# A change to a kernel

A Trainium2 kernel in Tile. Each change is traced through the code before it is run; then its result is given, and at the end why.

## The inputs

From the reference program:

~~~python
D_MODEL = 2048
BATCH = 1
SEQ = 256
DEPTH = 2
HGRN_DK = 128
HGRN_DV = 128
HGRN_HEADS = D_MODEL // (2 * HGRN_DV)
GDN_DK = 128
GDN_DV = 128
GDN_HEADS = D_MODEL // (2 * GDN_DV)
CONV_W = 4
CHUNK = 64
HGRN_KW = HGRN_HEADS * HGRN_DK
HGRN_VW = HGRN_HEADS * HGRN_DV
GDN_KW = GDN_HEADS * GDN_DK
GDN_VW = GDN_HEADS * GDN_DV
MIX_W = HGRN_VW + GDN_VW
IN_SPLITS = (HGRN_KW, HGRN_KW, HGRN_VW, HGRN_VW, GDN_KW, GDN_KW, GDN_VW, GDN_HEADS, GDN_HEADS, GDN_VW)
IN_W = sum(IN_SPLITS)
SB_HEADS = 16
SB_DH = D_MODEL // SB_HEADS
Q_BLOCK = 128
D_FF = 4 * D_MODEL
EPS = 1e-6
N_A_LAYERS = (DEPTH + 1) // 2
N_C_LAYERS = DEPTH // 2
kernel_name = "hgrn2_gdn_stickbreaking_hybrid"
_drawn_inputs = setup_inputs
def setup_inputs(seed: int = 0) -> dict:
    key = jax.random.key(seed)
    ks = jax.random.split(key, 20)
    def dense(k, shape, fan_in):
        return jax.random.normal(k, shape, jnp.float32) * (fan_in ** -0.5)
    def gain(k, shape):
        return 1.0 + 0.02 * jax.random.normal(k, shape, jnp.float32)
    dt = jnp.exp(jax.random.uniform(ks[5], (N_A_LAYERS, GDN_HEADS), jnp.float32,
                                    minval=float(np.log(1e-3)), maxval=float(np.log(1e-1))))
    return {
        "x": jax.random.normal(ks[0], (BATCH, SEQ, D_MODEL), jnp.float32),
        "mix_norm": gain(ks[1], (DEPTH, D_MODEL)),
        "a_w_in": dense(ks[2], (N_A_LAYERS, D_MODEL, IN_W), D_MODEL),
        "a_conv_w": dense(ks[3], (N_A_LAYERS, CONV_W, 2 * GDN_KW + GDN_VW), CONV_W),
        "a_a_log": jnp.log(jax.random.uniform(ks[4], (N_A_LAYERS, GDN_HEADS), jnp.float32,
                                              minval=1.0, maxval=16.0)),
        "a_dt_bias": dt + jnp.log(-jnp.expm1(-dt)),
        "a_lb_logits": 0.1 * jax.random.normal(ks[6], (N_A_LAYERS + 1, HGRN_KW), jnp.float32),
        "a_hgrn_norm": gain(ks[7], (N_A_LAYERS, HGRN_DV)),
        "a_gdn_norm": gain(ks[8], (N_A_LAYERS, GDN_DV)),
        "a_w_out": dense(ks[9], (N_A_LAYERS, MIX_W, D_MODEL), MIX_W),
        "c_w_qkv": dense(ks[10], (N_C_LAYERS, D_MODEL, 3 * SB_HEADS * SB_DH), D_MODEL),
        "c_w_o": dense(ks[11], (N_C_LAYERS, SB_HEADS * SB_DH, D_MODEL), SB_HEADS * SB_DH),
        "mlp_norm": gain(ks[12], (DEPTH, D_MODEL)),
        "mlp_w1": dense(ks[13], (DEPTH, D_MODEL, D_FF), D_MODEL),
        "mlp_w2": dense(ks[14], (DEPTH, D_FF, D_MODEL), D_FF),
        "final_norm": gain(ks[15], (D_MODEL,)),
    }
def setup_inputs(seed=0):
    import zlib
    import numpy as np
    out = dict(_drawn_inputs(seed))
    spreads = {}
    factors = {'mix_norm': 2.675,
     'a_lb_logits': 8.0,
     'a_hgrn_norm': 22.601,
     'a_gdn_norm': 22.859,
     'final_norm': 7.595,
     'mlp_norm': 8.0}
    for name, (base, spread) in spreads.items():
        noise = np.random.default_rng([zlib.crc32(name.encode()), seed]).standard_normal(out[name].shape)
        drawn = base * np.exp(spread * noise) if base else spread * noise
        out[name] = __import__('jax').numpy.asarray(drawn.astype(out[name].dtype))
    for name, factor in factors.items():
        out[name] = (out[name] * factor).astype(out[name].dtype)
    return out
~~~

## The kernel

This version passes the check below.

~~~python
from contextlib import ExitStack
import numpy as np
import concourse.bass as bass
import concourse.tile as tile
from concourse import mybir
from concourse._compat import with_exitstack
F32 = mybir.dt.float32
F32R = mybir.dt.float32r
U32 = mybir.dt.uint32
AF = mybir.ActivationFunctionType
ALU = mybir.AluOpType
PSUM = bass.MemoryType.PSUM
P = 128
T = 256
D = 2048
KT = D // P
KB = 8
NH = 8
CH = 4
EPS = 1e-6
LEVELS = 7
AHEAD = 3
SLOT = 4
C_ID, C_GT, C_LE, C_NT, C_MASK = 0, 1, 2, 3, 4
N_CST = 4 + LEVELS
G_MIX0, G_MLP0, G_MIX1, G_MLP1, G_FIN = (16 * i for i in range(5))
G_CONV = 80
G_LB0 = G_CONV + 96
G_LB1 = G_LB0 + 8
G_HN = G_LB1 + 8
G_GN = G_HN + 1
G_AL = G_GN + 1
G_DT = G_AL + 1
N_PRM = G_DT + 1
N_GDN = 3 * NH
N_HGR = 3 * NH
N_GATE = 2 * NH
@with_exitstack
def trunk_kernel(ctx, tc, xT, w_in, w_ab, w_out, w_qkv, w_o, w1, w2, prm_d, cst_d, outT):
    nc = tc.nc
    V, S, G, PE = nc.vector, nc.scalar, nc.gpsimd, nc.tensor
    S.preload_act_table_set("natural_log_exp_and_others")
    ctx.enter_context(tc.manual_schedule(engines={PE.engine}))
    const = ctx.enter_context(tc.tile_pool(name="const", bufs=1))
    keep = ctx.enter_context(tc.tile_pool(name="keep", bufs=1))
    wp = ctx.enter_context(tc.tile_pool(name="wp", bufs=4))
    ps_m = ctx.enter_context(tc.tile_pool(name="ps_m", bufs=3, space=PSUM))
    ps_x = ctx.enter_context(tc.tile_pool(name="ps_x", bufs=5, space=PSUM))
    small = ctx.enter_context(tc.tile_pool(name="small", bufs=2))
    def mm(out, lhsT, rhs, start=True, stop=True):
        return PE.matmul(out, lhsT, rhs, start=start, stop=stop)
    prm = const.tile([P, N_PRM], F32, name="prm")
    nc.scalar.dma_start(prm[:], prm_d)
    X = keep.tile([P, KT, T], F32, tag="X", name="x_in")
    for i in range(8):
        (nc.scalar, nc.gpsimd)[i % 2].dma_start(X[:, 2 * i : 2 * i + 2, :],
                                                xT[2 * i : 2 * i + 2].rearrange("k p t -> p k t"))
    cst = const.tile([P, N_CST, P], F32, name="cst")
    nc.gpsimd.dma_start(cst[:], cst_d)
    ident, gt_m, le_m, nt_m = (cst[:, i, :] for i in range(4))
    ones_d = const.tile([P, P], F32, name="ones_d")
    G.memset(ones_d[:], 1.0 / D)
    ones_h = const.tile([P, P], F32, name="ones_h")
    G.memset(ones_h[:], 1.0 / P)
    ones = const.tile([P, P], F32, name="ones")
    G.memset(ones[:], 1.0)
    nones = const.tile([P, P], F32, name="nones")
    G.memset(nones[:], -1.0)
    reset = const.tile([P, T], F32, name="reset")
    G.memset(reset[:], 1.0)
    for i in range(4):
        G.memset(reset[:, 64 * i : 64 * i + 1], 0.0)
    eps = const.tile([P, 1], F32, name="eps")
    G.memset(eps[:], EPS)
    one = const.tile([P, 1], F32, name="one")
    G.memset(one[:], 1.0)
    stream = []
    def unit(u):
        for b in range(KT // KB):
            stream.append(u[b])
    for i in range(3):
        unit(w_in[i])
    unit(w_ab)
    for i in range(3, N_GDN + N_HGR + N_GATE):
        unit(w_in[i])
    for i in range(KT):
        unit(w_out[i])
    def mlp_units(layer):
        for c in range(CH):
            for j in range(KT):
                unit(w1[layer, c, j])
            for j in range(KT):
                unit(w2[layer, c, j])
    mlp_units(0)
    for i in range(48):
        unit(w_qkv[i])
    for i in range(KT):
        unit(w_o[i])
    mlp_units(1)
    ready = []
    state = {"split": 0, "used": 0}
    def split_weights(src):
        cols = src.shape[1] // KB
        raw = wp.tile([P, KB, P], F32, tag="raw", name="raw")[:, :, :cols]
        nc.sync.dma_start(raw[:], src.rearrange("p (k c) -> p k c", k=KB))
        hi = wp.tile([P, KB, P], F32R, tag="hi", name="whi")[:, :, :cols]
        S.copy(hi[:], raw[:])
        lo = wp.tile([P, KB, P], F32R, tag="lo", name="wlo")[:, :, :cols]
        V.tensor_tensor(out=lo[:], in0=raw[:], in1=hi[:].bitcast(F32), op=ALU.subtract)
        return hi, lo
    def next_weights():
        while state["split"] < len(stream) and state["split"] <= state["used"] + AHEAD:
            ready.append(split_weights(stream[state["split"]]))
            state["split"] += 1
        state["used"] += 1
        return ready.pop(0)
    chains = []
    def chain(gen):
        chains.append([1, gen])
    def tick():
        for c in list(chains):
            c[0] -= 1
            if c[0] <= 0:
                try:
                    c[0] = next(c[1])
                except StopIteration:
                    chains.remove(c)
    def drain(ok=lambda: not chains):
        while not ok():
            tick()
    def project(ps, a):
        ahi, alo, have = a
        for b in range(KT // KB):
            hi, lo = next_weights()
            for j in range(KB):
                k = b * KB + j
                drain(lambda: k in have)
                mm(ps, hi[:, j, :], ahi[:, k, :], k == 0, False)
                mm(ps, hi[:, j, :], alo[:, k, :], False, False)
                mm(ps, lo[:, j, :], ahi[:, k, :], False, k == KT - 1)
                if j % SLOT == SLOT - 1:
                    tick()
    def pm(name):
        return ps_m.tile([P, 2, T], F32, tag="pm", name=name)
    def px(name):
        return ps_x.tile([P, 512], F32, tag="px", name=name)
    def new_h():
        hi = keep.tile([P, KT, T], F32R, tag="hhi", name="hhi")
        lo = keep.tile([P, KT, T], F32R, tag="hlo", name="hlo")
        return hi, lo, set()
    def new_o():
        hi = keep.tile([P, KT, T], F32R, tag="ohi", name="ohi")
        lo = keep.tile([P, KT, T], F32R, tag="olo", name="olo")
        return hi, lo, set()
    def halves(o, at, n, src):
        S.copy(o[0][:, at : at + n, :], src)
        V.tensor_tensor(out=o[1][:, at : at + n, :], in0=src, in1=o[0][:, at : at + n, :].bitcast(F32), op=ALU.subtract)
        o[2].update(range(at, at + n))
    def normed(j, h, gain):
        hi, lo, have = h
        g = prm[:, gain + j : gain + j + 1]
        S.mul(hi[:, j, :], X[:, j, :], g)
        V.scalar_tensor_tensor(out=lo[:, j, :], in0=X[:, j, :], scalar=g, in1=hi[:, j, :].bitcast(F32),
                               op0=ALU.mult, op1=ALU.subtract)
        have.add(j)
    def squares(j, acc, eng):
        sq = small.tile([P, T], F32, tag="sq", name="sq")
        S.activation(sq[:], X[:, j, :], AF.Square)
        if j == 0:
            eng.tensor_copy(acc[:], sq[:])
        else:
            eng.tensor_tensor(out=acc[:], in0=acc[:], in1=sq[:], op=ALU.add)
    class Scale:
        def __init__(self, eng, col=False):
            self.eng, self.acc = eng, small.tile([P, T], F32, tag="acc", name="acc", bufs=1)
            self.want_col, self.ready = col, False
        def finish(self, wait=1):
            self.row = small.tile([P, T], F32, tag="R", name="R", bufs=2)
            if self.want_col:
                self.col = small.tile([P, 2], F32, tag="rcol", name="rcol", bufs=1)
            yield wait
            ps = px("ps_rms")
            mm(ps[:, :T], ones_d[:], self.acc[:])
            v = small.tile([P, T], F32, tag="rms_v", name="rms_v", bufs=1)
            S.activation(v[:], ps[:, :T], AF.Identity, bias=eps[:])
            y = small.tile([P, T], F32, tag="rms_y", name="rms_y", bufs=1)
            S.activation(y[:], v[:], AF.Ln)
            S.activation(y[:], y[:], AF.Exp, scale=-0.5)
            a = small.tile([P, T], F32, tag="rms_a", name="rms_a", bufs=1)
            V.tensor_tensor(out=a[:], in0=y[:], in1=y[:], op=ALU.mult)
            V.scalar_tensor_tensor(out=a[:], in0=v[:], scalar=-0.5, in1=a[:], op0=ALU.mult, op1=ALU.mult)
            V.scalar_tensor_tensor(out=self.row[:], in0=a[:], scalar=1.5, in1=y[:], op0=ALU.add, op1=ALU.mult)
            self.ready = True
            if self.want_col:
                yield 3
                ps = px("ps_rcol")
                for i in range(2):
                    PE.transpose(ps[:, i * P : (i + 1) * P], self.row[:, i * P : (i + 1) * P], ident)
                V.tensor_copy(self.col[:], ps[:, : 2 * P].rearrange("p (i c) -> p i c", i=2)[:, :, 0])
        def wait(self):
            drain(lambda: self.ready)
            return self.row
    def both(R):
        return R[:, None, :].to_broadcast([P, 2, T])
    def log_sigmoid(out, x, t):
        S.activation(t, x, AF.Abs)
        S.activation(t, t, AF.Exp, scale=-1.0)
        S.activation(t, t, AF.Ln, bias=one[: t.shape[0]])
        V.scalar_tensor_tensor(out=out, in0=x, scalar=0.0, in1=t, op0=ALU.min, op1=ALU.subtract)
    h = new_h()
    scale = Scale(V, col=True)
    for j in range(KT):
        normed(j, h, G_MIX0)
    for j in range(KT):
        squares(j, scale.acc, V)
    chain(scale.finish(6))
    lb = const.tile([P, NH], F32, name="lb")
    oml = const.tile([P, NH], F32, name="oml")
    lbt = const.tile([P, 3, NH], F32, name="lbt")
    def lower_bounds():
        l0, l1 = prm[:, G_LB0 : G_LB0 + NH], prm[:, G_LB1 : G_LB1 + NH]
        V.tensor_tensor(out=lbt[:, 2, :], in0=l0, in1=l1, op=ALU.max)
        V.tensor_tensor(out=lbt[:, 0, :], in0=l0, in1=lbt[:, 2, :], op=ALU.subtract)
        V.tensor_tensor(out=lbt[:, 1, :], in0=l1, in1=lbt[:, 2, :], op=ALU.subtract)
        S.activation(lbt[:, 0:2, :], lbt[:, 0:2, :], AF.Exp)
        V.tensor_tensor(out=lbt[:, 2, :], in0=lbt[:, 0, :], in1=lbt[:, 1, :], op=ALU.add)
        V.reciprocal(lbt[:, 2, :], lbt[:, 2, :])
        V.tensor_tensor(out=lb[:], in0=lbt[:, 0, :], in1=lbt[:, 2, :], op=ALU.mult)
        V.tensor_scalar(out=oml[:], in0=lb[:], scalar1=-1.0, scalar2=1.0, op0=ALU.mult, op1=ALU.add)
    AB = 40
    with tc.tile_pool(name="mix", bufs=2) as mix:
        on = None
        heads_done = set()
        def big(tag):
            return mix.tile([P, 3, T + 3], F32, tag=tag, name=tag, bufs=1 if tag == "c" else 2)
        def flat(tag):
            return mix.tile([P, T], F32, tag=tag, name=tag)
        def pair(tag):
            return mix.tile([P, 2, P], F32, tag=tag, name=tag)
        gtok = mix.tile([P, 2, AB], F32, name="gtok", bufs=1)
        nbeta = mix.tile([P, 2, NH], F32, name="nbeta", bufs=1)
        dec0 = mix.tile([P, NH], F32, name="dec0", bufs=1)
        nega = mix.tile([NH, 1], F32, name="nega", bufs=1)
        def decays(pab, R):
            ab, abt, gb = (big(n)[:AB, 0, :T] for n in "zcy")
            V.tensor_tensor(out=ab[:], in0=pab[:AB, 0, :], in1=R[:AB, :], op=ALU.mult)
            V.tensor_scalar(out=ab[0:8, :], in0=ab[0:8, :], scalar1=prm[0:8, G_DT : G_DT + 1], scalar2=None, op0=ALU.add)
            S.activation(nega[:], prm[0:8, G_AL : G_AL + 1], AF.Exp)
            log_sigmoid(gb[:], ab[:], abt[:])
            S.activation(gb[32:AB, :], gb[32:AB, :], AF.Exp)
            V.scalar_tensor_tensor(out=gb[0:8, :], in0=ab[0:8, :], scalar=0.0, in1=abt[0:8, :], op0=ALU.max, op1=ALU.add)
            V.tensor_scalar(out=gb[0:8, :], in0=gb[0:8, :], scalar1=nega[:], scalar2=-1.0, op0=ALU.mult, op1=ALU.mult)
            yield 4
            pgt = px("pgt")
            for i in range(2):
                PE.transpose(pgt[:, i * 64 : i * 64 + AB], gb[:, i * P : (i + 1) * P], ident[:AB, :AB])
            V.tensor_copy(gtok[:], pgt[:, :128].rearrange("p (i c) -> p i c", i=2)[:, :, :AB])
            V.tensor_scalar(out=nbeta[:], in0=gtok[:, :, 32:AB], scalar1=-1.0, scalar2=None, op0=ALU.mult)
            yield 1
            pdec = px("pdec")
            mm(pdec[:, 0:8], gt_m, gtok[:, 0, 0:8])
            S.activation(dec0[:], pdec[:, 0:8], AF.Exp)
        def head_norm(po, w, dst):
            sq = mix.tile([P, T], F32, tag="hn_sq", name="hn_sq")
            S.activation(sq[:], po, AF.Square)
            yield 1
            ps = px("ps_hn")
            mm(ps[:, :T], ones_h[:], sq[:])
            S.activation(sq[:], ps[:, :T], AF.Ln, bias=eps[:])
            S.activation(sq[:], sq[:], AF.Exp, scale=-0.5)
            V.scalar_tensor_tensor(out=dst, in0=po, scalar=w, in1=sq[:], op0=ALU.mult, op1=ALU.mult)
        def halfwise(a, hs):
            return a[:].rearrange("p i (n m) -> p (i n) m", m=2 * hs)
        def gdn_head(hd, p0, p1, R):
            z = big("z")
            G.memset(z[:, :, 0:3], 0.0)
            V.tensor_tensor(out=z[:, 0:2, 3:], in0=p0[:], in1=both(R), op=ALU.mult)
            V.tensor_tensor(out=z[:, 2, 3:], in0=p1[:, 0, :], in1=R[:], op=ALU.mult)
            c = big("c")[:, :, :T]
            for i in range(3):
                w = G_CONV + 4 * (8 * i + hd)
                S.mul(c[:, i, :], z[:, i, 0:T], prm[:, w : w + 1])
                for j in range(1, 4):
                    V.scalar_tensor_tensor(out=c[:, i, :], in0=z[:, i, j : j + T], scalar=prm[:, w + j : w + j + 1],
                                           in1=c[:, i, :], op0=ALU.mult, op1=ALU.add)
            y = big("y")[:, :, :T]
            log_sigmoid(y[:], c[:], y[:])
            S.activation(y[:], y[:], AF.Exp)
            V.tensor_tensor(out=y[:], in0=y[:], in1=c[:], op=ALU.mult)
            sq = c[:, 0:2, :]
            S.activation(sq[:], y[:, 0:2, :], AF.Square)
            yield 7
            ps = px("ps_l2")
            mm(ps[:].rearrange("p (a t) -> p a t", a=2), ones[:], sq)
            rs = z[:, 0:2, :T]
            S.activation(rs[:], ps[:].rearrange("p (a t) -> p a t", a=2), AF.Ln, bias=eps[:])
            S.activation(rs[:], rs[:], AF.Exp, scale=-0.5)
            qk = mix.tile([P, 2, T], F32, tag="qk", name="qk")
            V.scalar_tensor_tensor(out=qk[:, 0, :], in0=y[:, 0, :], scalar=float(P) ** -0.5, in1=rs[:, 0, :],
                                   op0=ALU.mult, op1=ALU.mult)
            V.tensor_tensor(out=qk[:, 1, :], in0=y[:, 1, :], in1=rs[:, 1, :], op=ALU.mult)
            gh = pair("gh")
            for i in range(2):
                S.mul(gh[:, i, :], le_m, gtok[:, i, hd : hd + 1])
            Y = pair("Y")
            S.copy(Y[:], cst[:, C_ID, None, :].to_broadcast([P, 2, P]))
            yield 2
            pd = px("ps_d")
            mm(pd[:, : 2 * P], gt_m, gh[:].rearrange("p i t -> p (i t)"))
            mm(pd[:, 2 * P : 3 * P], ones[:], gh[:, 1, :])
            E = mix.tile([P, 3, P], F32, tag="E", name="E")
            S.activation(E[:], pd[:, : 3 * P].rearrange("p (i t) -> p i t", i=3), AF.Exp)
            Em = pair("Em")
            G.affine_select(out=Em[:], in_=E[:, 0:2, :], pattern=[[0, 2], [1, P]], base=0, channel_multiplier=-1,
                            compare_op=ALU.is_ge, fill=0.0)
            yield 1
            pk = px("ps_kk")
            for i in range(2):
                mm(pk[:, i * 2 * P : (i + 1) * 2 * P].rearrange("p (a t) -> p a t", a=2),
                   qk[:, 1, i * P : (i + 1) * P], qk[:, :, i * P : (i + 1) * P])
            pk4 = pk[:].rearrange("p (i a t) -> p i a t", i=2, a=2)
            MT = pair("MT")
            for i in range(2):
                V.scalar_tensor_tensor(out=MT[:, i, :], in0=pk4[:, i, 1, :], scalar=nbeta[:, i, hd : hd + 1],
                                       in1=E[:, i, :], op0=ALU.mult, op1=ALU.mult)
            V.copy_predicated(halfwise(Y, 1)[:, :, 1:], mask(0), halfwise(MT, 1)[:, :, 1:])
            Xi = pair("Xi")
            V.transpose(Xi[:].rearrange("p i t -> p (i t)"), Y[:].rearrange("p i t -> p (i t)"))
            qkT = pair("qkT")
            V.tensor_tensor(out=qkT[:], in0=pk4[:, :, 0, :], in1=Em[:], op=ALU.mult)
            yield 1
            pt = px("ps_tr")
            for i in range(2):
                PE.transpose(pt[:, i * P : (i + 1) * P], y[:, 2, i * P : (i + 1) * P], ident)
            PE.transpose(pt[:, 2 * P : 3 * P], qk[:, 1, 0:P], ident)
            v = pair("v")
            S.copy(v[:], pt[:, : 2 * P].rearrange("p (i c) -> p i c", i=2))
            kd = mix.tile([P, P], F32, tag="kd", name="kd")
            S.mul(kd[:], pt[:, 2 * P : 3 * P], dec0[:, hd : hd + 1])
            qkd = pair("qkd")
            V.tensor_tensor(out=qkd[:], in0=qk[:, :, P:], in1=E[:, 2:3, :].to_broadcast([P, 2, P]), op=ALU.mult)
            yield 1
            for l in range(1, LEVELS):
                hs = 1 << l
                pu = px("ps_u")
                for i in range(2):
                    mm(pu[:, i * P : (i + 1) * P], MT[:, i, :], Xi[:, i, :])
                U = pair("U")
                S.copy(U[:], pu[:, : 2 * P].rearrange("p (i c) -> p i c", i=2))
                yield 1
                pz = px("ps_z")
                for i in range(2):
                    mm(pz[:, i * 64 : (i + 1) * 64].rearrange("p (n m) -> p n m", m=hs), U[:, i, :],
                       Y[:, i, :].rearrange("p (n m) -> p n m", m=2 * hs)[:, :, hs:])
                V.copy_predicated(halfwise(Y, hs)[:, :, hs:], mask(l), pz[:, :P].rearrange("p (n m) -> p n m", m=hs))
                if l < 5:
                    Xi = pair("Xi")
                    V.transpose(Xi[:].rearrange("p i t -> p (i t)"), Y[:].rearrange("p i t -> p (i t)"))
                elif l == 5:
                    for b in (0, 64):
                        V.transpose(Xi[b + 32 : b + 64, :, b : b + 32], Y[b : b + 32, :, b + 32 : b + 64])
                yield 1
            vn = pair("vn")
            pv = px("ps_vn")
            mm(pv[:, 0:P], Y[:, 0, :], v[:, 0, :])
            S.mul(vn[:, 0, :], pv[:, 0:P], gtok[:, 0, 32 + hd : 33 + hd])
            yield 1
            pS = px("ps_s")
            mm(pS[:, 0:P], kd[:], vn[:, 0, :])
            St = mix.tile([P, P], F32, tag="St", name="St")
            S.copy(St[:], pS[:, 0:P])
            yield 1
            pr = px("ps_r")
            mm(pr[:, 0:P], qkd[:, 1, :], St[:])
            V.tensor_tensor(out=v[:, 1, :], in0=v[:, 1, :], in1=pr[:, 0:P], op=ALU.subtract)
            yield 1
            pv1 = px("ps_vn1")
            mm(pv1[:, 0:P], Y[:, 1, :], v[:, 1, :])
            S.mul(vn[:, 1, :], pv1[:, 0:P], gtok[:, 1, 32 + hd : 33 + hd])
            yield 1
            po = px("ps_o")
            mm(po[:, 0:P], vn[:, 0, :], qkT[:, 0, :])
            mm(po[:, P:T], St[:], qkd[:, 0, :], True, False)
            mm(po[:, P:T], vn[:, 1, :], qkT[:, 1, :], False, True)
            yield from head_norm(po[:, :T], prm[:, G_GN : G_GN + 1], on[:, NH + hd, :])
            heads_done.add(NH + hd)
        def mask(l):
            return cst[:, C_MASK + l, :].rearrange("p (n m) -> p n m", m=1 << l).bitcast(U32)
        def hgrn_head(hd, p0, p1, R, rcol):
            z = big("z")[:, 0:2, :T]
            V.tensor_tensor(out=z[:], in0=p0[:], in1=both(R), op=ALU.mult)
            c, y = big("c")[:, :, :T], big("y")[:, :, :T]
            ls, l = c[:, 0:2, :], y[:, 0:2, :]
            vT = flat("vT")
            S.copy(vT[:], p1[:, 0, :])
            log_sigmoid(ls, z[:], l)
            S.activation(ls[:], ls[:], AF.Exp)
            q = y[:, 2, :]
            V.tensor_tensor(out=q[:], in0=z[:, 0, :], in1=ls[:, 0, :], op=ALU.mult)
            lf = c[:, 2, :]
            S.activation(lf[:], ls[:, 1, :], AF.Ln, bias=lb[:, hd : hd + 1], scale=oml[:, hd : hd + 1])
            k = y[:, 0, :]
            V.scalar_tensor_tensor(out=k[:], in0=z[:, 1, :], scalar=0.0, in1=l[:, 1, :], op0=ALU.max, op1=ALU.add)
            S.activation(k[:], k[:], AF.Exp, scale=-1.0)
            S.mul(k[:], k[:], oml[:, hd : hd + 1])
            bc = flat("bc")
            V.tensor_tensor_scan(out=bc[:], data0=reset[:], data1=lf[:], initial=0.0, op0=ALU.mult, op1=ALU.add)
            t01 = mix.tile([P, 1], F32, tag="ht01", name="ht01")
            V.tensor_tensor(out=t01[:], in0=bc[:, 63:64], in1=bc[:, 127:128], op=ALU.add)
            yield 2
            pt = px("ps_htr")
            v = pair("v")
            for i in range(2):
                PE.transpose(pt[:, i * P : (i + 1) * P], vT[:, i * P : (i + 1) * P], ident)
            for i in range(2):
                S.mul(v[:, i, :], pt[:, i * P : (i + 1) * P], rcol[:, i : i + 1])
            yield 5
            att = mix.tile([P, 3, P], F32, tag="E", name="att")
            diag = att[:, 0:2, :]
            pdg = px("ps_dg")
            for i in range(2):
                mm(pdg[:, i * P : (i + 1) * P], k[:, i * P : (i + 1) * P], q[:, i * P : (i + 1) * P])
            V.tensor_tensor(out=diag, in0=pdg[:, :T].rearrange("p (i t) -> p i t", i=2),
                            in1=cst[:, C_ID, None, :].to_broadcast([P, 2, P]), op=ALU.mult)
            for l in range(LEVELS + 1):
                hs = 1 << l
                E = flat("Y")
                if l < 6:
                    nb = T // (2 * hs)
                    b3 = bc[:].rearrange("p (n m) -> p n m", n=nb)
                    d = flat("hd")
                    G.tensor_tensor(out=d[:].rearrange("p (n m) -> p n m", n=nb), in0=b3,
                                    in1=b3[:, :, hs - 1 : hs].to_broadcast([P, nb, 2 * hs]), op=ALU.subtract)
                    d3, E3 = (a[:].rearrange("p (n m) -> p n m", n=nb) for a in (d, E))
                    S.activation(E3[:, :, :hs], d3[:, :, :hs], AF.Exp, scale=-1.0)
                    S.activation(E3[:, :, hs:], d3[:, :, hs:], AF.Exp)
                elif l == 6:
                    b3, E3 = (a[:].rearrange("p (n m) -> p n m", n=2) for a in (bc, E))
                    S.activation(E3[:, :, hs:], b3[:, :, hs:], AF.Exp)
                    for i in range(2):
                        S.activation(E3[:, i, :hs], b3[:, i, :hs], AF.Exp, scale=-1.0, bias=b3[:, i, 63:64])
                else:
                    S.activation(E[:, 0:64], bc[:, 0:64], AF.Exp, scale=-1.0, bias=t01[:])
                    S.activation(E[:, 64:128], bc[:, 64:128], AF.Exp, scale=-1.0, bias=bc[:, 127:128])
                    S.activation(E[:, 128:192], bc[:, 128:192], AF.Exp)
                    S.activation(E[:, 192:256], bc[:, 192:256], AF.Exp, bias=bc[:, 191:192])
                W = flat("W")
                nb = T // (2 * hs)
                q3, k3, E3, W3 = (a[:].rearrange("p (n m) -> p n m", n=nb) for a in (q, k, E, W))
                V.tensor_tensor(out=W3[:, :, hs:], in0=q3[:, :, hs:], in1=E3[:, :, hs:], op=ALU.mult)
                V.tensor_tensor(out=W3[:, :, :hs], in0=k3[:, :, :hs], in1=E3[:, :, :hs], op=ALU.mult)
                yield 1
                pa = px("ps_a")
                if l == LEVELS:
                    mm(pa[:, :P], W[:, :P], W[:, P:])
                    S.copy(att[:, 2, :], pa[:, :P])
                else:
                    for i in range(2):
                        mm(pa[:, i * 64 : (i + 1) * 64].rearrange("p (n m) -> p n m", m=hs), W[:, i * P : (i + 1) * P],
                           W[:, i * P : (i + 1) * P].rearrange("p (n m) -> p n m", m=2 * hs)[:, :, hs:])
                    V.copy_predicated(halfwise(diag, hs)[:, :, hs:], mask(l), pa[:, :P].rearrange("p (n m) -> p n m", m=hs))
            yield 1
            po = px("ps_ho")
            mm(po[:, :T].rearrange("p (i t) -> p i t", i=2), v[:, 0, :], att[:, 0:3:2, :], True, False)
            mm(po[:, P:T], v[:, 1, :], att[:, 1, :], False, True)
            yield from head_norm(po[:, :T], prm[:, G_HN : G_HN + 1], on[:, hd, :])
            heads_done.add(hd)
        def three(names):
            p0, p1 = pm(names[0]), pm(names[1])
            project(p0[:, 0, :], h)
            project(p0[:, 1, :], h)
            project(p1[:, 0, :], h)
            return p0, p1
        def gate(o, hd, pg, R):
            z = big("z")[:, 0:2, :T]
            V.tensor_tensor(out=z[:], in0=pg[:], in1=both(R), op=ALU.mult)
            ls = big("y")[:, 0:2, :T]
            log_sigmoid(ls[:], z[:], ls[:])
            S.activation(ls[:], ls[:], AF.Exp)
            V.tensor_tensor(out=ls[:], in0=ls[:], in1=z[:], op=ALU.mult)
            while not {hd, hd + 1} <= heads_done:
                yield 1
            V.tensor_tensor(out=ls[:], in0=ls[:], in1=on[:, hd : hd + 2, :], op=ALU.mult)
            halves(o, hd, 2, ls[:])
        p0, p1 = three(("pqk", "pv"))
        R = scale.wait()
        on = keep.tile([P, KT, T], F32, tag="X", name="on")
        pab = pm("pab")
        project(pab[:AB, 0, :], h)
        chain(decays(pab, R))
        lower_bounds()
        drain()
        chain(gdn_head(0, p0, p1, R))
        for hd in range(1, NH):
            p0, p1 = three(("pqk", "pv"))
            chain(gdn_head(hd, p0, p1, R))
        for hd in range(NH):
            p0, p1 = three(("pqf", "pi"))
            chain(hgrn_head(hd, p0, p1, R, scale.col))
        o = new_o()
        for i in range(NH):
            pg = pm("pg")
            project(pg[:, 0, :], h)
            project(pg[:, 1, :], h)
            chain(gate(o, (NH + 2 * i) % KT, pg, R))
        drain()
    X = keep.tile([P, KT, T], F32, tag="X", name="x_res")
    for i in range(4):
        nc.gpsimd.dma_start(X[:, 4 * i : 4 * i + 4, :], xT[4 * i : 4 * i + 4].rearrange("k p t -> p k t"))
    def add_to_x(o, each=None):
        for i in range(KT // 2):
            ps = pm("pw")
            project(ps[:, 0, :], o)
            project(ps[:, 1, :], o)
            V.tensor_tensor(out=X[:, 2 * i : 2 * i + 2, :], in0=X[:, 2 * i : 2 * i + 2, :], in1=ps[:], op=ALU.add)
            if each is not None:
                each(2 * i)
                each(2 * i + 1)
    def to_norm(o, gain, col=False):
        h, scale = new_h(), Scale(G, col)
        def each(j):
            normed(j, h, gain)
            squares(j, scale.acc, G)
        add_to_x(o, each)
        chain(scale.finish(4))
        return h, scale
    def mlp(h, scale, after):
        for c in range(CH):
            o = new_o()
            for i in range(KT // 2):
                ps = pm("pf")
                project(ps[:, 0, :], h)
                project(ps[:, 1, :], h)
                t = small.tile([P, 2, T], F32, tag="relu", name="relu")
                V.scalar_tensor_tensor(out=t[:], in0=ps[:], scalar=0.0, in1=both(scale.wait()), op0=ALU.max, op1=ALU.mult)
                S.activation(t[:], t[:], AF.Square)
                halves(o, 2 * i, 2, t[:])
            if c < CH - 1:
                add_to_x(o)
        return after(o)
    h, scale = to_norm(o, G_MLP0)
    h, scale = mlp(h, scale, lambda o: to_norm(o, G_MIX1, True))
    with tc.tile_pool(name="sb", bufs=2) as sb:
        R2 = sb.tile([P, 2, T], F32, name="R2", bufs=1)
        atts = []
        N3 = 3 * P
        def strict(a):
            blocks = a[:].rearrange("p (i t) -> p i t", i=3)[:, 0:3:2, :]
            G.affine_select(out=blocks, in_=blocks, pattern=[[0, 2], [1, P]], base=0, channel_multiplier=-1,
                            compare_op=ALU.is_gt, fill=0.0)
        def weights_of_head(hd, p0):
            qk = sb.tile([P, 2, T], F32, tag="sqk", name="sqk")
            V.tensor_tensor(out=qk[:], in0=p0[:], in1=R2[:], op=ALU.mult)
            yield 2
            pz = px("ps_sz")
            mm(pz[:, :T], qk[:, 1, :P], qk[:, 0, :])
            mm(pz[:, T:N3], qk[:, 1, P:], qk[:, 0, P:])
            z = sb.tile([P, N3], F32, tag="sz", name="sz")
            S.copy(z[:], pz[:, :N3])
            l = sb.tile([P, N3], F32, tag="sl", name="sl")
            S.activation(l[:], z[:], AF.Abs)
            S.activation(l[:], l[:], AF.Exp, scale=-1.0)
            S.activation(l[:], l[:], AF.Ln, bias=one[:])
            V.scalar_tensor_tensor(out=l[:], in0=z[:], scalar=0.0, in1=l[:], op0=ALU.max, op1=ALU.add)
            strict(l)
            yield 5
            pc = px("ps_sc")
            mm(pc[:, :T], nt_m, l[:, :T], True, False)
            mm(pc[:, P:T], nones[:], l[:, T:], False, True)
            mm(pc[:, T:N3], nt_m, l[:, T:])
            V.tensor_tensor(out=z[:], in0=z[:], in1=pc[:, :N3], op=ALU.add)
            a = sb.tile([P, N3], F32, tag="satt", name="satt", bufs=16)
            S.activation(a[:], z[:], AF.Exp)
            strict(a)
            atts.append(a)
        def outputs(o, i, p0, rcol):
            vs = []
            vT = sb.tile([P, 2, T], F32, tag="svT", name="svT")
            S.copy(vT[:], p0[:])
            yield 1
            for j in range(2):
                pt = px("ps_str")
                v = sb.tile([P, 2, P], F32, tag="sv", name="sv", bufs=3)
                for n in range(2):
                    PE.transpose(pt[:, n * P : (n + 1) * P], vT[:, j, n * P : (n + 1) * P], ident)
                for n in range(2):
                    S.mul(v[:, n, :], pt[:, n * P : (n + 1) * P], rcol[:, n : n + 1])
                vs.append(v)
            yield 1
            for j in range(2):
                hd, v = 2 * i + j, vs[j]
                drain(lambda: len(atts) > hd)
                a = atts[hd]
                po = px("ps_so")
                mm(po[:, :T], v[:, 0, :], a[:, :T], True, False)
                mm(po[:, P:T], v[:, 1, :], a[:, T:], False, True)
                halves(o, hd, 1, po[:, :T].rearrange("p (i t) -> p i t", i=1))
        for hd in range(16):
            p0 = pm("psqk")
            project(p0[:, 0, :], h)
            project(p0[:, 1, :], h)
            if hd == 0:
                R = scale.wait()
                S.mul(R2[:, 0, :], R[:], float(P) ** -0.5)
                V.tensor_copy(R2[:, 1, :], R[:])
            chain(weights_of_head(hd, p0))
        o = new_o()
        for i in range(8):
            p0 = pm("psv")
            project(p0[:, 0, :], h)
            project(p0[:, 1, :], h)
            chain(outputs(o, i, p0, scale.col))
        drain(lambda: len(o[2]) >= 14)
        h, scale = to_norm(o, G_MLP1)
    fin = []
    def last(o):
        scale = Scale(V)
        xg = keep.tile([P, KT, T], F32, tag="hhi", name="xg")
        def each(j):
            S.mul(xg[:, j, :], X[:, j, :], prm[:, G_FIN + j : G_FIN + j + 1])
            squares(j, scale.acc, V)
        add_to_x(o, each)
        chain(scale.finish(1))
        R = scale.wait()
        out = outT.rearrange("k p t -> p k t")
        for i, n, eng, q in ((11, 5, G, nc.gpsimd), (0, 4, V, nc.sync), (4, 4, V, nc.scalar), (8, 3, V, nc.sync)):
            y = xg[:, i : i + n, :]
            eng.tensor_tensor(out=y, in0=y, in1=R[:, None, :].to_broadcast([P, n, T]), op=ALU.mult)
            q.dma_start(out[:, i : i + n, :], y)
    mlp(h, scale, last)
def constants():
    c = np.zeros((P, N_CST, P), np.float32)
    r, s = np.arange(P)[:, None], np.arange(P)[None, :]
    c[:, C_ID] = r == s
    c[:, C_GT] = r > s
    c[:, C_LE] = r <= s
    c[:, C_NT] = -1.0 * (r >= s)
    for l in range(LEVELS):
        hs = 1 << l
        full = (r // (2 * hs) == s // (2 * hs)) & (r % (2 * hs) < hs) & (s % (2 * hs) >= hs)
        c[:, C_MASK + l] = np.tile(full.reshape(P, -1, 2 * hs)[:, :, hs:].reshape(P, 64), (1, 2))
    return c
def units(w):
    K, N = w.shape
    u = w.reshape(K // (KB * P), KB, P, N // P, P).transpose(3, 0, 2, 1, 4)
    return np.ascontiguousarray(u).reshape(N // P, K // (KB * P), P, KB * P)
def columns(v):
    return np.asarray(v).reshape(-1, P).T
def lay_out(i):
    w = i["a_w_in"][0]
    hq, hf, hi, hg, gq, gk, gv = (np.arange(1024) + 1024 * n for n in range(7))
    ga, gb, gg = np.arange(7168, 7176), np.arange(7176, 7184), np.arange(7184, 8208)
    order = []
    for hd in range(NH):
        s = slice(hd * P, (hd + 1) * P)
        order += [gq[s], gk[s], gv[s]]
    for hd in range(NH):
        s = slice(hd * P, (hd + 1) * P)
        order += [hq[s], hf[s], hi[s]]
    order += [gg, hg]
    arrays = {"w_in": units(w[:, np.concatenate(order)])}
    ab = np.zeros((D, 40), np.float32)
    ab[:, 0:8], ab[:, 32:40] = w[:, ga], w[:, gb]
    arrays["w_ab"] = np.ascontiguousarray(ab.reshape(KT // KB, KB, P, 40).transpose(0, 2, 1, 3)).reshape(KT // KB, P, KB * 40)
    arrays["w_out"] = units(i["a_w_out"][0])
    w = i["c_w_qkv"][0]
    order = []
    for hd in range(16):
        order += [np.arange(hd * P, (hd + 1) * P), np.arange(hd * P, (hd + 1) * P) + D]
    order.append(np.arange(2 * D, 3 * D))
    arrays["w_qkv"] = units(w[:, np.concatenate(order)])
    arrays["w_o"] = units(i["c_w_o"][0])
    arrays["w1"] = np.stack([units(a).reshape(CH, KT, KT // KB, P, KB * P) for a in i["mlp_w1"]])
    arrays["w2"] = np.stack([np.stack([units(b) for b in a.reshape(CH, D, D)]) for a in i["mlp_w2"]])
    prm = np.zeros((P, N_PRM), np.float32)
    for at, v in ((G_MIX0, i["mix_norm"][0]), (G_MLP0, i["mlp_norm"][0]), (G_MIX1, i["mix_norm"][1]),
                  (G_MLP1, i["mlp_norm"][1]), (G_FIN, i["final_norm"])):
        prm[:, at : at + KT] = columns(v)
    prm[:, G_CONV : G_CONV + 96] = i["a_conv_w"][0].T.reshape(24, P, 4).transpose(1, 0, 2).reshape(P, 96)
    prm[:, G_LB0 : G_LB0 + 8], prm[:, G_LB1 : G_LB1 + 8] = columns(i["a_lb_logits"][0]), columns(i["a_lb_logits"][1])
    prm[:, G_HN], prm[:, G_GN] = i["a_hgrn_norm"][0], i["a_gdn_norm"][0]
    prm[:8, G_AL], prm[:8, G_DT] = i["a_a_log"][0], i["a_dt_bias"][0]
    arrays["prm"] = prm
    arrays["cst"] = constants()
    arrays["xT"] = np.ascontiguousarray(i["x"][0].T).reshape(KT, P, T)
    return arrays
_ORDER = ["xT", "w_in", "w_ab", "w_out", "w_qkv", "w_o", "w1", "w2", "prm", "cst"]
def kernel(**inputs):
    import concourse.bacc as bacc
    from concourse.bass_utils import run_bass_kernel_spmd
    arrays = lay_out({k: np.asarray(v) for k, v in inputs.items()})
    nc = bacc.Bacc("TRN2", target_bir_lowering=False, num_devices=1)
    args = [nc.dram_tensor(f"in_{n}", arrays[n].shape, F32, kind="ExternalInput").ap() for n in _ORDER]
    out = nc.dram_tensor("outT", (KT, P, T), F32, kind="ExternalOutput").ap()
    with tile.TileContext(nc) as tc:
        trunk_kernel(tc, *args, out)
    r = run_bass_kernel_spmd(nc, [{f"in_{n}": arrays[n] for n in _ORDER}], core_ids=[0])
    return np.ascontiguousarray(r.results[0]["outT"].reshape(D, T).T).reshape(1, T, D)
~~~

## The check

Each version is built for the chip and then run in the instruction-level simulator with its race detector on. The run must end, and the outputs must be finite and agree with the reference within bounds. A version can fail by a data race, a semaphore race, a deadlock, NaN or inf, wrong values, a read of memory that it has not written, or a refusal by the build. The simulator fills memory that was never written with NaN and refuses most reads of bytes that still belong to an earlier tile. Tile gives a tile its slot at its first write; tiles of one tag take their slots in the order in which the code first writes them, while other ready work may be reordered; a deadlock over slots is found when the kernel is built. The race detector takes semaphore waits and drains, with what follows from them, as order. Queue order serves between TensorE's matmuls and transposes, except in the row-tile case below; on another engine it does not order a compute instruction's write after an earlier compute instruction's read, whatever the distance. It also counts as data races, when nothing orders them, two engines on one PSUM bank and 32-partition quadrant, reads included; two matmuls from different row tiles of one tiling mode into one bank and quadrant; and two Pool instructions in which different Q7 cores both read or both write the same 16 partitions, the cores being counted from each operand's start partition. A wait on an engine's compute instruction covers its earlier compute instructions. Most reads of SBUF or PSUM bytes last written under another tensor's name are refused, padding included.

## Change 1, to the kernel above

~~~diff
--- before.py
+++ after.py
@@ -359,7 +359,7 @@
                 elif l == 5:
                     for b in (0, 64):
                         V.transpose(Xi[b + 32 : b + 64, :, b : b + 32], Y[b : b + 32, :, b + 32 : b + 64])
-                yield 1
+                yield 2
             vn = pair("vn")
             pv = px("ps_vn")
             mm(pv[:, 0:P], Y[:, 0, :], v[:, 0, :])
@@ -369,7 +369,7 @@
             mm(pS[:, 0:P], kd[:], vn[:, 0, :])
             St = mix.tile([P, P], F32, tag="St", name="St")
             S.copy(St[:], pS[:, 0:P])
-            yield 1
+            yield 2
             pr = px("ps_r")
             mm(pr[:, 0:P], qkd[:, 1, :], St[:])
             V.tensor_tensor(out=v[:, 1, :], in0=v[:, 1, :], in1=pr[:, 0:P], op=ALU.subtract)
~~~

### Trace

1. The diff, hunk by hunk.
   - Hunk 1: the `yield` closing each level of `for l in range(1, LEVELS)` in `gdn_head` goes from 1 to 2, six times per head. It lengthens the lives of `Y`, `MT`, `Xi`, `v`, `kd`, `qkd`, `qkT` (pool `mix`, 2 slots a tag) and moves the `px` tiles in PE order.
   - Hunk 2: the `yield` after `S.copy(St[:], ...)` goes from 1 to 2, touching the same tags plus `vn` and `St`. No shape, index or operand changes.

2. The clock. `project` ticks at `j` = 3 and 7 in each of 2 batches, so 4 ticks. `three` makes three projections, so consecutive heads start 12 ticks apart. `drain(lambda: k in have)` adds none, since `have` is full. `tick` walks `chains` oldest first.

3. Local ticks of a GDN head, old: first segment 1, l2 8, decay 10, kk 11, transposes 12, level 1 at 13/14, level 6 at 23/24, vn 25, St 26, pr 27, pv1 28, po 29, norm 30.
   New: level l has `pu` at 13+3(l-1) and `pz` one later. Level 1 is 13/14, level 3 is 19/20, level 6 is 28/29. Then vn 31, St 32, pr 34, pv1 35, po 36, norm 37.

4. Does `Xi` run out? Allocations fall at 11, 14, 17, 20, 23; last PE reads at 13, 16, 19, 22, 28. The next head allocates at 23 and 26. At 26 its own earlier tile was last read at 25, leaving two live. Even taking the older head's slot works, as that head's tick-28 read comes first in its tick. `U` lives one tick per head, two heads at most; `MT` lives 11 to 28 and returns for head n+2 at 35. These close.

5. Does `Y` run out between GDN heads? It is first written at 8, last read by `mm(pv1[:, 0:P], Y[:, 1, :], v[:, 1, :])` at 35. Head n+2 writes its own at 32, which must await tick 35. Its first PE user of anything derived from it is `pu` at 24+13 = 37. PE alone is under `manual_schedule`; other ready ACT and DVE work may pass the blocked copy. No cycle here.

6. `qkT` of head n+2 (35) awaits `po` of n at 36, holding `pk` meanwhile. Only `pv1`, `pz` and `po` need `px` around then, and 5 slots exist. `qkd` of n+2 at 36 also awaits that `po`, issued earlier in the tick. `v` and `kd` of n+2 come at 36, after 35 and 32. These close too.

7. The change from GDN to HGRN. An HGRN head shares tag `Y`: `E = flat("Y")`, with `flat` and `pair` both taking 2 slots of `mix`. Its local ticks: first segment 1, transposes 3, `diag` and level 0 `E`/`W` at 8, level 0 `mm(pa...)` at 9, level 3 at 12, level 7 at 16, `po` at 17.
   HGRN head 0 starts 24 ticks after GDN head 6 and 12 after GDN head 7. In head 6's ticks, its level 0 `E` is written at 32 and its matmul reading `W` is issued at 33.

8. Who holds the two `Y` slots at 32? Head 6 holds one from 8 until `pv1` at 35. Head 7 holds the other from 20 until 47. Could level 0 `E` take a third? `bufs=2`, so no. Could head 6's be given back earlier? `pv1` reads `Y[:, 1, :]`, so no.

9. The wait is followed through. Level 0 `E` needs head 6's slot, released only after head 6's `pv1`. `W` is `q3`/`k3` times `E3`, so it needs `E`. The level 0 matmul reads `W` and stands at 33 in PE's fixed order. `pv1` stands at 35, behind it. The Trainium skill's TensorE page states that matmuls start and complete in program order; only LDWEIGHTS is pulled ahead. The circle closes: PE matmul → `W` → `E` → slot of `Y` → `pv1` → PE matmul.
   With the old yields `pv1` stood at 28, before 32, leaving one slot for the eight `E` tiles.

10. Tag `v` at the same place: HGRN head 0 first writes it at 27 of head 6, both slots held until 35, but PE reads it only at 41. It merely holds one `px`. No further fault arises there.

11. Weighing. No new operand or unwritten read appears, and dependencies are still derived by Tile. The only fault found is the slot cycle on tag `Y`, certain because PE order and first-write order within the tag are both fixed. It should surface while the kernel is being built, before any value is computed. The forecast is a deadlock.

Verdict before the run: it deadlocks (chance of passing: 4 in 100).

### Result

The version deadlocked.

~~~text
DeadlockException: Deadlock detected!
Tile x_res_6617 (needed by I-6618, InstDMACopy from kernel.py::509) is waiting for a slot of tag 'X' of pool 'keep' (bufs=1); all of that tag's slots are held by on_417.
Tile hd_3339 (needed by I-3340, InstTensorTensor from kernel.py::432) is waiting for a slot of tag 'hd' (without tag= or offset=, a tile's tag is its name) of pool 'mix' (bufs=2); all of that tag's slots are held by hd_3277, hd_3307.
Tile Y_3276 (needed by I-3279, InstActivation from kernel.py::435) is waiting for a slot of tag 'Y' (without tag= or offset=, a tile's tag is its name) of pool 'mix' (bufs=2); all of that tag's slots are held by Y_2608, Y_2944.
Tile v_3155 (needed by I-3158, InstActivation from kernel.py::416) is waiting for a slot of tag 'v' (without tag= or offset=, a tile's tag is its name) of pool 'mix' (bufs=2); all of that tag's slots are held by v_2715, v_3051.
Tile whi_3348 (needed by I-3349, InstTensorCopy from kernel.py::107) is waiting for a slot of tag 'hi' of pool 'wp' (bufs=4); all of that tag's slots are held by whi_3138, whi_3184, whi_3224, whi_3286.
Tile raw_3606 (needed by I-3607, InstDMACopy from kernel.py::105) is waiting for a slot of tag 'raw' (without tag= or offset=, a tile's tag is its name) of pool 'wp' (bufs=4); all of that tag's slots are held by raw_3346, raw_3417, raw_3506, raw_3562.
If the tiles on a line above must be live at the same time, raise bufs= for their tag or give some of them another tag.
  line 695, in kernel: with tile.TileContext(nc) as tc:
~~~

## Trying a fix

Step 9 found it: Y_3276 is the level 0 `E` waiting behind Y_2608 and Y_2944, the two GDN tiles of step 8. The repair must free `E` from tag `Y`; tag `gh` has equal tiles, last read at tick 10, and costs no space.

~~~diff
--- before.py
+++ after.py
@@ -425,5 +425,5 @@
             for l in range(LEVELS + 1):
                 hs = 1 << l
-                E = flat("Y")
+                E = flat("gh")
                 if l < 6:
                     nb = T // (2 * hs)
~~~

Head 7's `gh` is last read at tick 22 of head 6, before the first `E` at 32, so both slots are free and the level 0 matmul no longer waits for `pv1`. HGRN's `v` still waits until 35, holding one of five `px` tiles, but is read only at 41. Both lengthened yields stay. A second cycle or a semaphore race from the new timing remains possible, though none appears in the counted lives. Chance of passing: 87 in 100.

The patched version passed the check.

The run confirms that, with `E` on tag `gh`, the build orders the whole kernel and the check passes with both lengthened yields kept; the patched version was not run on a chip. The patch cures the fault and gives up no part of the change. Its price is that `E` now shares the two slots of `gh`, idle by then. The try says that the repair must free `E` from tag `Y`, which is too strict: by the same count a third slot of tag `Y`, for 1 KiB more per partition, would also let level 0 `E` be written. A tag of its own for `E` would take 2 KiB more. Neither was run.

## Why change 1 failed

A tile may wait for a slot only if the last use that frees the slot does not itself wait, through data, slots or a fixed engine order, for work that needs the waiting tile. Here `bufs=2` sets the slots and `manual_schedule` fixes the order on PE; the message's slot list shows the wait, and the PE order in the code closes the circle. Before the change, the shorter yields put the freeing `pv1` ahead of the first `E`, so two slots served both kinds of head.

On a chip. The build stops while the instructions are being ordered, so no program exists and nothing reaches a chip.

The trace in hindsight. Steps 8 and 9 decided it, and their ticks recount correctly. Step 6 is false in "Only `pv1`, `pz` and `po` need `px` around then": the `ps_tr` tile of head n+2 also takes a `px` slot at tick 36. With `pk` that makes five tiles for five slots, so its conclusion stands. Step 1 is false in saying that hunk 2 touches the same tags: its `yield` comes after the last reads of `MT`, `Xi` and `kd`, so beside `vn` and `St` it lengthens only `Y`, `v`, `qkd` and `qkT`; nothing later rests on this. Step 10's wait shows in the message as `v_3155`, held off by `v_2715` and `v_3051`; the patched version leaves tag `v` as it was and passes, so that wait was no fault by itself.

To carry over. When a `yield` count changes in a chain whose PE order is fixed, recount the last PE read of each shared tag against the first write and first dependent matmul of the later chains using that tag, of the same kind or another, here `flat("Y")` after `pair("Y")` with two slots.
